# A change to a kernel

A Trainium2 kernel in raw Bass. Each change is traced through the code before it is run; then its result is given, and at the end why.

## The inputs

From the reference program:

~~~python
D_MODEL = 1024
BATCH = 1
SEQ = 1024
DEPTH = 2
DEC_BATCH = 8
DEC_SEQ = 16
PAST_LEN = 1024
CHUNK = 64
A_HEADS = 8
A_KV_HEADS = 2
A_GROUP = A_HEADS // A_KV_HEADS
HEAD_DIM = 64
A_Q = A_HEADS * HEAD_DIM
A_KV = A_KV_HEADS * HEAD_DIM
WINDOW = 128
WIN_CHUNKS = WINDOW // CHUNK
ROPE_DIM = HEAD_DIM // 4
ROPE_THETA = 500000.0
CONV_CH = D_MODEL // 2
CONV_W = 31
M_HEADS = 4
M_WIDTH = D_MODEL
M_DIM = M_WIDTH // M_HEADS
QK_CONV_W = 4
D_FF = 4 * D_MODEL
EVEN_IN = A_Q + 2 * A_KV + 2 * CONV_CH
EVEN_MIX = A_Q + CONV_CH
ODD_IN = 4 * M_WIDTH + 2 * M_HEADS
N_EVEN = (DEPTH + 1) // 2
N_ODD = DEPTH // 2
EPS = 1e-6
kernel_name = 'hybrid_streaming_swa_conformer_mlstm_step'
~~~

The reference program's inputs, by name, type and shape:

~~~text
x_prompt: float32 [1, 1024, 1024]
x_sample: float32 [8, 16, 1024]
cache_swa_k: float32 [1, 8, 128, 2, 64]
cache_swa_v: float32 [1, 8, 128, 2, 64]
state_conv: float32 [1, 8, 30, 512]
state_qk_conv: float32 [1, 8, 3, 2048]
state_mlstm_C: float32 [1, 8, 4, 256, 256]
state_mlstm_n: float32 [1, 8, 4, 256]
state_mlstm_m: float32 [1, 8, 4]
norm_mix_g: float32 [2, 1024]
norm_ffn_g: float32 [2, 1024]
norm_out_g: float32 [1024]
w_in_even: float32 [1, 1024, 1792]
attn_sink: float32 [1, 8]
conv_w: float32 [1, 31, 512]
conv_b: float32 [1, 512]
conv_ln_g: float32 [1, 512]
conv_ln_b: float32 [1, 512]
w_out_even: float32 [1, 1024, 1024]
w_in_odd: float32 [1, 1024, 4104]
qk_conv_w: float32 [1, 4, 2048]
qk_conv_b: float32 [1, 2048]
gate_b_i: float32 [1, 4]
gate_b_f: float32 [1, 4]
mlstm_norm_g: float32 [1, 1024]
w_out_odd: float32 [1, 1024, 1024]
w_ff1: float32 [2, 1024, 4096]
w_ff2: float32 [2, 4096, 1024]
~~~

## The kernel

This version passes the check below. Parts that the changes do not touch are left out, as marked.

~~~python
import concourse.bass as bass
from concourse import mybir
from contextlib import ExitStack
F32 = mybir.dt.float32
F32R = mybir.dt.float32r
ALU = mybir.AluOpType
ACT = mybir.ActivationFunctionType
AX = mybir.AxisListType.X
P = 128
D = 1024
KT = D // P
TP = 1024
NB, TB = 8, 16
T = TP + NB * TB
NT = 3
TN = T // NT
EPS = 1e-6
# ... lines 18 to 35 left out
NM = T // PH
MN = NM // NT
# ... lines 38 to 79 left out
K_ID, K_ONE, K_PERM, K_CAUS, K_BLK = range(5)
# ... lines 81 to 96 left out
def build(nc, t):
    es = ExitStack()
    with es:
        def sb(name, shape, dt=F32):
            return es.enter_context(nc.sbuf_tensor(name, shape, dt))
        def sem(name):
            return es.enter_context(nc.semaphore(name))
# ... lines 104 to 106 left out
        w_raw = sb("w_raw", [P, 2, D])
        w_hi = sb("w_hi", [P, 2, D], F32R)
        w_lo = sb("w_lo", [P, 2, D], F32R)
# ... lines 110 to 114 left out
        rbc = sb("rbc", [P, T])
        mid = sb("mid", [P, 6784])
# ... lines 117 to 119 left out
        psum = es.enter_context(nc.psum_tensor("psum", [P, 8, 512], F32))
        ident = mats[:, K_ID, :]
        ones = mats[:, K_ONE, :]
# ... lines 123 to 125 left out
            def take(*shape):
                n = 1
                for s in shape:
                    n *= s
                v = buf[:, at[0]:at[0] + n]
                at[0] += n
                if len(shape) == 2:
                    v = v.rearrange("p (a b) -> p a b", a=shape[0])
                if len(shape) == 3:
                    v = v.rearrange("p (a b c) -> p a b c", a=shape[0], b=shape[1])
                return v
            return take
        take = carve(mid)
# ... lines 139 to 144 stand in the diff
        uy = take(2, NG, UCOL)
        take = carve(high)
        qT = take(4, T)
        kT = take(T)
        v128 = take(NCH, P)
        kc = take(NB, SK)
        take = carve(high)
        hst = take(CT, NB, HP)
        take = carve(high[:, T:])
        toep = take(RING, REACH, P)
        take = carve(high[:, 5 * T:])
        shifted = take(CT * NG, REACH * PH)
        taps_rev = take(CT, CW)
        same = take(GC)
        last_u = take(CT, HP)
        take = carve(mid)
# ... lines 161 to 163 left out
        take = carve(mid)
# ... lines 165 to 172 left out
        lnsq = uy.rearrange("p a g n -> p (a g n)")[:, 0:SQ_SLOTS * TN].rearrange("p (a b) -> p a b", a=SQ_SLOTS)
# ... lines 174 to 186 left out
        take = carve(mid)
# ... lines 188 to 199 left out
        wcb = take(MH, 16)
        wch = take(16)
        mend = take(16)
        ws8 = take(NB)
        sm = take(2, 8)
        wd = take(MH * 16)
        junk = take(MD)
        Q_INT, Q_WS, Q_G, Q_EM = range(4)
        cols_in, mats_in, cs_tab_in, cache_in, hist_in = [sem(n) for n in (
            "cols_in", "mats_in", "cos_sin_in", "cache_in", "hist_in")]
        x_in = [sem(f"x_in{k}") for k in range(KT)]
        w_in = [sem(f"w_in{s}") for s in range(2)]
# ... lines 212 to 218 stand in the diff
        taps_turned, taps_out, taps_in, hist_set, state_set = [sem(n) for n in (
            "taps_turned", "taps_out", "taps_in", "hist_set", "state_set")]
        toep_done, conv_sum, conv_read, bias_done = [sem(n) for n in (
            "toep_done", "conv_sum", "conv_read", "bias_done")]
        u_in = [sem(f"u_in{j}") for j in range(CT)]
        conv_in = [sem(f"conv_in{j}") for j in range(CT)]
        conv_out = [sem(f"conv_state_out{j}") for j in range(CT)]
        ln_sq, ln_v, ln_rstd, ln_scaled, ln_y, ln_hi, ln_lo = [sem("ln_" + n) for n in (
            "sq", "var", "rstd", "scaled", "y", "hi", "lo")]
        q_staged, s_done, stat_done, m_done, p_done, t_done, pt_done, ptb_done, pe_step, pv_done, den_done, o_done, ot_done, \
            ahi_done, mixed = [sem("att_" + n) for n in (
                "staged", "scores", "stat", "max", "probs", "tr", "tr_copied", "tr_last_copied", "step", "pv", "den", "out", "out_tr",
                "hi", "mixed")]
        spilled, gates_act, gate_rows, g_out = sem("spilled"), sem("gates_act"), sem("gate_rows"), sem("gate_out")
        par_in, head_set, qconv, qsilu, osig, vtr, vcp = [sem("m_" + n) for n in (
            "par_in", "head_set", "conv", "silu", "ogate", "vtr", "vcopied")]
        qh_in = [sem(f"m_hist_in{i}") for i in range(4)]
        qh_out = [sem(f"m_hist_out{i}") for i in range(4)]
        es_done, e_done, st_done, intra_done, kw_done, ab_done, tb_done, num_done, c_done, cu_done, dn_done, ss_done, \
            sc_own, sc_done, hn_done, ht_done, mix_done = [sem("m_" + n) for n in (
                "scores", "decay", "gated", "intra", "kw", "numer", "inter_scaled", "num", "delta", "state", "den",
                "ss", "pow", "scale", "hn", "hT", "mix")]
        cs_in = [sem(f"m_cs_in{s}") for s in range(NCS)]
        cs_out = [sem(f"m_cs_out{s}") for s in range(NCS)]
        qx_done, kwm_done, csc_done, csu_done, cp_out, mix_out = [sem("m_" + n) for n in (
            "qx", "kwm", "sample_delta", "sample_state", "prompt_out", "mix_out")]
        gact_own = sem("gates_act_own")
        vc_in, v_old_out, act_step = sem("cached_values_in"), sem("v_old_out"), sem("act_step")
        piece_done, piece_out = sem("piece_done"), sem("piece_out")
        back_high, back_split = sem("back_high"), sem("back_split")
# ... lines 249 to 265 stand in the diff
            d = (p_ - p + k) // 2
            if isinstance(c, int) and not 0 <= 2 * (c - d) + p_ < UNITS:
                return None
            return (c - d if d else c), p_
        def first_two(n):
            return isinstance(n, int) and n < 2
        def is_sample(c):
            return isinstance(c, int) and c >= NCH
        def result_places(c, p):
            if is_sample(c):
                b = 2 * (c - NCH) + p
                at = slice(TP + TB * b, TP + TB * (b + 1))
                return [(h_, slice(0, 4), at, psum[h_, 6 + p, P + h_.start:P + h_.stop].rearrange(
# ... lines 279 to 289 left out
        def out3(b):
            s = 3 * (b % 2)
            return psum[:, s:s + 3, 0:TN]
        def by3(v):
            return v.rearrange("p (a b) -> p a b", a=NT)
        def gain(m, k):
            return cols[:, C_G + KT * m + k:C_G + KT * m + k + 1]
        def tok(i):
            return slice(i * TN, (i + 1) * TN)
# ... lines 299 to 328 left out
        def _(pool):
# ... lines 330 to 347 left out
            def build(n):
# ... lines 349 to 353 left out
                nc.gpsimd.tensor_tensor(
                    toep[:, n % RING, :, :].rearrange("p a (c f) -> p a c f", f=PH),
                    shifted[:, n, :].rearrange("p (a f) -> p a f", f=PH).unsqueeze(2).to_broadcast(full),
                    same.unsqueeze(1).unsqueeze(3).to_broadcast(full), ALU.mult).then_inc(toep_done, 1)
# ... lines 358 to 374 left out
            def scaled(i):
                pool.wait_ge(ln_rstd, i + 1)
                nc.gpsimd.tensor_tensor(
                    conv_tok(i), conv_tok(i),
                    by_phase(zs[:, tok(i)]).unsqueeze(1).to_broadcast([P, CT, PH, MN]), ALU.mult).then_inc(ln_scaled, 1)
            def conv_split(i):
                pool.wait_ge(ln_y, CT * (i + 1))
                pool.wait_ge(block_done, B_OUT0)
                hi, lo = [v[:, CT:2 * CT, tok(i)].rearrange("p j (m f) -> p j f m", f=PH) for v in (a_hi, a_lo)]
# ... lines 384 to 387 left out
            for i in range(NT):
                scaled(i)
            single(U_OUT0 + 1, U_OUT0)
            for i in range(NT):
# ... lines 392 to 403 left out
            def head(h, last):
# ... lines 405 to 409 left out
                for p in range(NLC + 1):
                    s = p % 2
                    pool.wait_ge(ss_done, 9 * h + (p + 1))
                    nc.gpsimd.tensor_tensor(sm[:, s, 4:5], sm[:, s, 3:4], cols[:, C_POW:C_POW + 1], ALU.add)\
# ... lines 414 to 424 left out
                            .then_inc(back_high, 1)
                        pool.wait_ge(back_high, k + 1)
                        nc.gpsimd.tensor_tensor(a_lo[:, k, :], back[:, k, :], a_hi[:, k, :].bitcast(F32),
                                                ALU.subtract).then_inc(back_split, 1)
                    if p in (1, 2):
                        head_unit(p + 7)
                    if p in (7, 8) and not last:
                        head_unit(p + 3)
            with pool.Fori(0, MH - 1) as h:
                head(h, False)
            head(MH - 1, True)
            with pool.Fori(0, 3) as i:
                for s in range(2):
# ... lines 438 to 444 stand in the diff
        def _(pe):
            mm = nc.tensor.matmul
            tr = nc.tensor.transpose
            def passes(s, k, kk, b, hi, lo, first, last):
                z = 3 * (b % 2)
                n = 0
                for w, a in ((w_hi, hi), (w_hi, lo), (w_lo, hi)):
                    for i in range(NT):
                        r = mm(psum[:, z + i, 0:TN], w[:, s, k * P:(k + 1) * P], a[:, kk, tok(i)],
                               start=first and n == 0, stop=last and n == 2)
                    n += 1
                return r
            def unit(s, units, b, free, ready=None):
                pe.wait_ge(w_split, units)
                if free is not None:
                    pe.wait_ge(evicted, free)
                for k in range(KT):
                    if ready is not None:
                        ready(k)
                    r = passes(s, k, k, b, a_hi, a_lo, k == 0, k == KT - 1)
                r.then_inc(block_done, 1)
            def aux(n, cells, done=True):
                if n >= 2:
                    pe.wait_ge(aux_read, n - 1)
                bank = 6 + n % 2
                for c in cells:
                    if len(c) == 3:
                        lo_, hi_, (a, b_, st_, sp_) = c
                        r = mm(psum[:, bank, lo_:hi_], a, b_, start=st_, stop=sp_)
                    else:
                        rows_, lo_, hi_, a = c
                        r = tr(psum[0:rows_, bank, lo_:hi_], a, ident)
# ... lines 477 to 488 stand in the diff
                unit(u0 % 2, u0 + 1, b0, b0 - 1, split_ready(base, sums))
                def chunk(c):
                    for j in range(1, FK):
                        u, b = u0 + j, b0 + j
                        unit(u % 2, 8 * c + (u + 1), b, 12 * c + (b - 1))
                    for j in range(4):
                        u = u0 + FK + j
                        pe.wait_ge(w_split, 8 * c + (u + 1))
                        for o in range(2):
                            b = b0 + FK + 2 * j + o
                            pe.wait_ge(evicted, 12 * c + (b - 1))
                            for k in range(FK):
                                if j == 0 and o == 0:
                                    pe.wait_ge(h_done, FK * c + (FK * FC * (b0 > B_GATE) + k + 1 + ONE))
                                r = passes(u % 2, FK * o + k, k, b, h_hi, h_lo, k == 0, k == FK - 1)
                            r.then_inc(block_done, 1)
                with pe.Fori(0, FC - 1) as c:
                    chunk(c)
                    unit(u0 % 2, 8 * c + (u0 + 9), b0, 12 * c + (b0 + 11))
# ... lines 508 to 515 stand in the diff
                if n == 0:
                    pe.wait_ge(aux_read, AX_KROPE)
                if g == 0:
                    pe.wait_ge(u_in[j], 16 * NG)
                pe.wait_ge(toep_done, n + 1)
                if n >= BURST:
                    pe.wait_ge(conv_read, n // 2 - 1)
                for a in range(REACH):
                    r = mm(psum[:, bank, at:at + YCOL], toep[:, n % RING, REACH - 1 - a, :], uy[:, j % 2, g, a:a + YCOL],
                           start=a == 0, stop=a == REACH - 1)
                r.then_inc(conv_sum, 1)
            def rope(n, i, b, src):
                pe.wait_ge(evicted, b + 1)
                aux(n + i, [(0, TN, (mats[:, K_PERM, :], src[:, tok(i)], True, True))])
            def flip_v(g):
                if g < 4:
                    aux(AX_V + g, [(P, P * i, P * i + P, vT[:, CH * (4 * g + i):CH * (4 * g + i) + P]) for i in range(4)])
                else:
                    aux(AX_V + g, [(TB, P * i, P * i + P,
                                    vT[:, TP + TB * (4 * g - 16 + i):TP + TB * (4 * g - 15 + i)]) for i in range(4)])
            def ln_sums(i):
                pe.wait_ge(bias_done, CT)
                aux(AX_LN + i, [(0, TN, (ones, conv_tok(i, j), j == 0, j == CT - 1)) for j in range(CT)])
            def ln_squares(i):
                pe.wait_ge(ln_sq, CT * (i + 1))
                aux(AX_SQ + i, [(0, TN, (ones, lnsq[:, (CT * i + j) % SQ_SLOTS, :], j == 0, j == CT - 1))
                                for j in range(CT)])
            def beside(u):
                def ready(k):
                    if u == 11:
                        if k == 1:
                            pe.wait_ge(conv_read, CT * NG // 2)
                        if 1 <= k < 4:
                            rope(AX_KROPE, k - 1, 8, kT)
# ... lines 550 to 560 left out
            for u in range(2, U_OUT0):
                unit(u % 2, u + 1, u, u - 1, beside(u))
# ... lines 563 to 566 left out
                for i in range(NT):
# ... lines 568 to 596 left out
            def flip(c, p):
# ... lines 598 to 604 left out
                if is_sample(c):
                    tr(psum[:, 2 + 2 * p, 0:P], pr[:, p, 0:P], ident)
                    r = tr(psum[0:TB, 2 + 2 * p, P:2 * P], pr[:, p, P:SK], ident)
                else:
                    for v in range(2):
                        for g, w, k0, _ in key_blocks(c):
                            r = tr(psum[0:w, 2 + 2 * p + g, P * v:P * v + P], pr[:, p, 192 * v + k0:192 * v + k0 + w],
                                   ident)
# ... lines 613 to 634 left out
            def flip_out(c, p):
                pe.wait_ge(o_done, 2 * c + p + 1)
                tr(psum[:, 6 + p, P:2 * P], (obs if is_sample(c) else ob)[:, p, :], ident).then_inc(ot_done, 1)
# ... lines 638 to 643 left out
            pe.wait_ge(aux_read, AX_R1)
            attention_steps(pe, step)
            pe.wait_ge(mixed, 2 * NCH + NB)
            def normed_conv(k):
                if k == CT:
                    pe.wait_ge(ln_lo, NT)
            for j in range(2):
                unit(j, U_OUT0 + j + 1, j, B_OUT0 + j - 1, None if j else normed_conv)
            with pe.Fori(1, 4) as i:
                for s in range(2):
                    unit(s, 2 * i + (U_OUT0 + s + 1), s, 2 * i + (B_OUT0 + s - 1))
            ff(U_FF0, B_FF0, KT, (AX_R1, 1))
            unit(0, U_GATE + 1, B_GATE, B_GATE - 1, split_ready(2 * KT, (AX_R2, 2)))
            for j in range(3):
                unit((U_HEAD + j) % 2, U_HEAD + j + 1, B_HEAD + j, B_HEAD + j - 1)
            pe.wait_ge(gates_act, 4)
            for g in range(3):
                aux(AX_GT + g, [(P, P * i, P * i + P, rows[:, P * (4 * g + i):P * (4 * g + i + 1)])
                                for i in range(min(4, NLC + 1 - 4 * g))])
            pe.wait_ge(gate_rows, GATE_ROWS)
            aux(AX_WC, [(0, MH * 16, (ones[0:MH, :], wd[0:MH, :], True, True))])
            pe.wait_ge(aux_read, AX_R3)
            def head(h, last):
                def turn(n, src):
                    if n >= 2:
                        pe.wait_ge(vcp, 10 * h + (n - 1))
                    for j in range(2):
                        r = tr(psum[:, 6 + n % 2, P * j:P * j + P], src(j), ident)
                    r.then_inc(vtr, 1)
                for j in range(2, 6):
                    b = B_HEAD + j
                    if j > 2:
                        unit((U_HEAD + j) % 2, 8 * h + (U_HEAD + j + 1), b, 8 * h + (b - 1))
# ... lines 677 to 683 left out
                unit((U_HEAD + 6) % 2, 8 * h + (U_HEAD + 7), b, 8 * h + (b - 1))
# ... lines 685 to 687 left out
                def piece(m):
# ... lines 689 to 698 left out
                    for k in range(KT):
                        for q, (w, a) in enumerate(((w_hi, a_hi), (w_hi, a_lo), (w_lo, a_hi))):
                            r = mm(psum[:, PIECE_BANK, 0:TN], w[:, s, k * P:(k + 1) * P], a[:, k, tok(i)],
                                   start=k == 0 and q == 0, stop=k == KT - 1 and q == 2)
                    r.then_inc(piece_done if i < 2 else block_done, 1)
                def scores(p):
# ... lines 705 to 710 left out
                    mm(psum[:, s, 0:P], ident, mats[:, K_CAUS if c < NLC else K_BLK, :], start=False, stop=True)
                    for k in range(2):
                        r = mm(psum[:, s, P:2 * P], mk[:, k, q], mq[:, k, q], start=k == 0, stop=k == 1)
                    if c < NLC:
                        for k in range(2):
                            r = tr(psum[:, s, 2 * P + P * k:3 * P + P * k], mk[:, k, q], ident)
# ... lines 717 to 742 left out
                def hidden_back(p):
# ... lines 744 to 748 left out
                    for k in range(2):
                        r = tr(psum[:, 2 + k, HT:HT + P], hn[:, p % 2, P * k:P * k + P], ident)
# ... lines 751 to 781 left out
                if not last:
# ... lines 783 to 785 left out
                    unit((U_HEAD + 2) % 2, 8 * h + (U_HEAD + 11), b, 8 * h + (b - 1))
            with pe.Fori(0, MH - 1) as h:
                head(h, False)
            head(MH - 1, True)
            pe.wait_ge(mix_done, 9 * MH + ONE)
            pe.wait_ge(csu_done, 8 * MH + ONE)
            def heads_split(k):
                if k < KT - 2:
                    pe.wait_ge(back_split, k + 1)
                else:
                    pe.wait_ge(lo_done, 3 * KT + (k - KT + 3))
            for j in range(8):
                u, b = U_OUT1 + j, B_OUT1 + j
# ... lines 799 to 804 stand in the diff
            for counted in [h_done, mix_done, csu_done, mix_out, cp_out] + cs_out + qh_out:
                dve.sem_inc(counted, ONE)
            def rest(m, k, n, src=None, g=None):
                dve.wait_ge(hi_done, n)
                src = x[:, k, :] if src is None else src
                V.scalar_tensor_tensor(out=a_lo[:, k, :], in0=src, scalar=1.0 if m is None else gain(m, k),
                                       in1=a_hi[:, k, :].bitcast(F32), op0=ALU.mult, op1=ALU.subtract)\
                    .then_inc(lo_done, 1)
            def add_squares(m, k):
                n = KT * m + k
                dve.wait_ge(sq_done, n + 1)
                q = (sq, hid)[k % 2]
                if k == 0:
                    V.tensor_copy(ssq[:, :], q).then_inc(ssq_done, 1)
                else:
# ... lines 820 to 832 stand in the diff
            def residual(b, count, k, x_ready=None):
                dve.wait_ge(block_done, count)
                if x_ready is not None:
                    dve.wait_ge(x_in[k], x_ready)
                V.tensor_tensor(by3(x[:, k, :]), out3(b), by3(x[:, k, :]), ALU.add).then_inc(evicted, 1)
            def ff(b0, m, last):
                hb = FK * FC * (b0 > B_GATE)
                def up(c, j):
                    dve.wait_ge(block_done, 12 * c + (b0 + j + 1))
                    dve.wait_ge(h_done, FK * c + (hb + j + ONE))
                    V.scalar_tensor_tensor(out=by3(hid), in0=out3(b0 + j), scalar=0.0, in1=by3(rbc[:, :]),
                                           op0=ALU.max, op1=ALU.mult).then_inc(evicted, 1)
                    dve.wait_ge(hsq_done, FK * c + (hb + j + 1))
# ... lines 846 to 849 left out
                    for k in range(KT):
                        residual(b0 + FK + k, 12 * c + (b0 + FK + k + 1), k)
                for j in range(FK):
                    up(FC - 1, j)
                for k in range(KT):
                    residual(b0 + FK + k, 12 * (FC - 1) + (b0 + FK + k + 1), k)
                    if not last:
                        rest(m, k, (m if m < 3 else m + 1) * KT + k + 1)
                    add_squares(m, k)
            dve.wait_ge(cols_in, 16)
            dve.wait_ge(mats_in, 16)
            V.memset(shifted[:, :, :], 0.0)
            V.memset(hst[:, :, :, 0:HP - HIST], 0.0)
# ... lines 863 to 868 stand in the diff
            def glu(j):
                if j > 0:
                    dve.wait_ge(u_done, j)
                project(2 * j, za)
                project(2 * j + 1, zs)
                dve.wait_ge(sig_done, j + 1)
                u = ud[:, j, :, :]
                V.tensor_tensor(u[:, :, REACH - 1:PCOL], za[:, 0:TP].rearrange("p (m s) -> p s m", s=PH),
                                zs[:, 0:TP].rearrange("p (m s) -> p s m", s=PH), ALU.mult)
                V.tensor_tensor(blocks(u)[:, :, :, REACH - 1:SCOL],
                                za[:, TP:T].rearrange("p (b h s) -> p s b h", b=NB, s=PH),
                                zs[:, TP:T].rearrange("p (b h s) -> p s b h", b=NB, s=PH), ALU.mult).then_inc(u_done, 1)
            def rope(n, dst, tile):
                for i in range(NT):
                    dve.wait_ge(aux_done, n + i + 1)
                    V.tensor_tensor(za[:, tok(i)], psum[:, 6 + (n + i) % 2, 0:TN], sin[:, tok(i)], ALU.mult)\
                        .then_inc(aux_read, 1)
                    V.tensor_tensor(dst[:, tok(i)], dst[:, tok(i)], cos[:, tok(i)], ALU.mult).then_inc(rope_done, 1)
                    dve.wait_ge(aux_read, n + i + 1)
                    dve.wait_ge(rope_done, 2 * (NT * tile + i) + 1)
                    V.tensor_tensor(dst[:, tok(i)], dst[:, tok(i)], za[:, tok(i)], ALU.add).then_inc(rope_done, 1)
            rows_v = zs[:, :]
            def centre(i):
                dve.wait_ge(aux_done, AX_LN + i + 1)
                for j in range(CT):
                    r = V.scalar_tensor_tensor(out=conv_tok(i, j), in0=by_phase(psum[:, 6 + (AX_LN + i) % 2, 0:TN]),
                                               scalar=-1.0 / (CT * P), in1=conv_tok(i, j),
                                               op0=ALU.mult, op1=ALU.add)
                r.then_inc(aux_read, 1)
            def variance(i):
                n = AX_SQ + i
                dve.wait_ge(aux_done, n + 1)
                V.tensor_scalar(rows_v[:, tok(i)], psum[:, 6 + n % 2, 0:TN], 1.0 / (CT * P), EPS,
                                ALU.mult, ALU.add).then_inc(aux_read, 1)
                dve.wait_ge(aux_read, n + 1)
                V.reciprocal(rows_v[:, tok(i)], rows_v[:, tok(i)]).then_inc(ln_v, 1)
            for j in range(CT):
                glu(j)
            project(8, kT)
            project(9, vT)
            for j in range(CT):
                dve.wait_ge(conv_out[j], 32)
            project(10, qT[:, 0, :])
            dve.wait_ge(cs_tab_in, 32)
            rope(AX_KROPE, kT, 0)
            for g in range(6):
                dve.wait_ge(aux_done, AX_V + g + 1)
                n, dst = (P, v128[:, 4 * g:4 * g + 4, :]) if g < 4 else (TB, v16[0:TB, 4 * g - 16:4 * g - 12, :])
                V.tensor_copy(dst, psum[0:n, 6 + g % 2, :].rearrange("p (a b) -> p a b", a=4)).then_inc(aux_read, 1)
            dve.wait_ge(cache_in, 16)
            dve.wait_ge(rope_done, 2 * NT)
            V.tensor_copy(kc[:, :, WIN:SK], sample(kT[:, TP:T], 0, TB)).then_inc(kc_done, 1)
            project(11, qT[:, 1, :])
            for i in range(NT):
                centre(i)
            rope(AX_Q0, qT[:, 0, :], 1)
            rope(AX_Q1, qT[:, 1, :], 2)
            project(12, qT[:, 2, :])
            for i in range(NT):
                variance(i)
            rope(AX_Q2, qT[:, 2, :], 3)
            project(13, qT[:, 3, :])
            rope(AX_Q3, qT[:, 3, :], 4)
            def stage(c, p):
                n = 2 * c + p
# ... lines 934 to 940 left out
            def maxima(c, p):
                n = 2 * c + p
                width, col = (1, 4) if is_sample(c) else (2, 2 * p)
                if is_sample(c):
                    src = psum[:, p, 0:SK].unsqueeze(1)
# ... lines 946 to 955 left out
            def denominators(c, p):
                n, width = 2 * c + p, 1 if is_sample(c) else 2
                dve.wait_ge(p_done, n + 1)
                V.tensor_tensor(st[:, p, 8:8 + width], st[:, p, 6:6 + width], st[:, p, 10:10 + width], ALU.add)\
# ... lines 960 to 963 left out
                V.reciprocal(st[:, p, 12:12 + width], st[:, p, 8:8 + width]).then_inc(den_done, 1)
            def output(c, p):
# ... lines 966 to 974 left out
                else:
                    r = V.tensor_tensor(ob[:, p, :].rearrange("p (v d) -> p v d", v=2),
                                        psum[:, 6 + p, 0:P].rearrange("p (v d) -> p v d", v=2),
                                        st[:, p, 12:14].unsqueeze(2).to_broadcast([P, 2, HD]), ALU.mult)
# ... lines 979 to 1000 left out
            dve.wait_ge(rope_done, 2 * NT * 5)
# ... lines 1002 to 1016 left out
            token_scale(AX_R1, 1)
            ff(B_FF0, 2, False)
            token_scale(AX_R2, 2)
# ... lines 1020 to 1035 left out
            V.tensor_tensor(by3(gz)[0:64], gsrc[0:64], by3(rbc[:, :])[0:64], ALU.mult).then_inc(evicted, 1)
            dve.wait_ge(evicted, B_GATE + 1)
            row(V.tensor_scalar(gt[0:64, :], gz[0:64, :], cols[0:64, C_GB:C_GB + 1], None, ALU.add))
# ... lines 1039 to 1042 left out
            row(V.tensor_tensor_scan(gb[R4, :], gp[R4, :], glf[R4, :], 0.0, ALU.mult, ALU.add))
# ... lines 1044 to 1049 left out
            row(V.tensor_tensor_scan(gm[R4, :], gd[R4, :], gz[R4, :], 0.0, ALU.add, ALU.max))
            V.tensor_tensor(mend[R4, 0:8], gb[R4, LC - 1:TP:LC], gm[R4, LC - 1:TP:LC], ALU.add)
            row(V.tensor_tensor(mend[R4, 8:16], gb[R4, TP + TB - 1:T:TB], gm[R4, TP + TB - 1:T:TB], ALU.add))
            first_values(1)
            row(V.memset(gp[R4, 0:LC], 0.0))
            row(V.tensor_copy(gp[R4, LC:TP].rearrange("p (c t) -> p c t", t=LC),
                              mend[R4, 0:7].unsqueeze(2).to_broadcast([MH, NLC - 1, LC])))
            row(V.tensor_copy(gp[R4, TP:T].rearrange("p (c t) -> p c t", t=TB),
                              m0.unsqueeze(2).to_broadcast([MH, NB, TB])))
            row(V.tensor_copy(gd[R4, 0:TP].rearrange("p (c t) -> p c t", t=LC),
                              gm[R4, LC - 1:TP:LC].unsqueeze(2).to_broadcast([MH, NLC, LC])))
            row(V.tensor_copy(gd[R4, TP:T].rearrange("p (c t) -> p c t", t=TB),
                              gm[R4, TP + TB - 1:T:TB].unsqueeze(2).to_broadcast([MH, NB, TB])))
# ... lines 1063 to 1072 left out
            row(V.tensor_tensor(wd[R4, :].rearrange("p (h i) -> p h i", h=MH), wc16[R4, :].unsqueeze(1).to_broadcast([MH, MH, 16]),
                                cols[R4, C_MH:C_MH + MH * 16].rearrange("p (h i) -> p h i", h=MH), ALU.mult))
            assert rowc[0] == GATE_ROWS
            for g in range(3):
                dve.wait_ge(aux_done, AX_GT + g + 1)
                k = min(4, NLC + 1 - 4 * g)
                V.tensor_copy(rtc[:, 4 * g:4 * g + k, :, :],
                              psum[:, 6 + (AX_GT + g) % 2, 0:P * k].rearrange("p (c q r) -> p c q r", c=k, q=4)[:, :, :, 0:MH])\
                    .then_inc(aux_read, 1)
            dve.wait_ge(aux_done, AX_WC + 1)
            V.tensor_copy(wcb[:, :, :], psum[:, 6 + AX_WC % 2, 0:MH * 16].rearrange("p (h i) -> p h i", h=MH))\
                .then_inc(aux_read, 1)
            dve.wait_ge(aux_read, AX_WC + 1)
# ... lines 1086 to 1089 left out
            def head(h, last):
# ... lines 1091 to 1100 left out
                def qk_ext(j):
# ... lines 1102 to 1106 left out
                    V.tensor_tensor(e[:, QH:QH + 2 * TN].rearrange("p (a b) -> p a b", a=2), z[:, 0:2, :],
                                    by3(rbc[:, :])[:, 0:2, :], ALU.mult)
                    V.tensor_tensor(e[:, QH + 2 * TN:QH + TP], z[:, 2, 0:TP - 2 * TN], rbc[:, 2 * TN:TP], ALU.mult)
                    V.tensor_tensor(sample(e[:, QH + TP:QEXT], QH, QH + TB), sample(z[:, 2, TP - 2 * TN:TN], 0, TB),
                                    sample(rbc[:, TP:T], 0, TB), ALU.mult).then_inc(evicted, 1)
# ... lines 1112 to 1114 left out
                    dst = mk[:, i, :] if i < 2 else mq[:, i - 2, :]
                    es_ = e[:, QH + TP:QEXT].rearrange("p (b w) -> p b w", w=QH + TB)
                    for r in range(QW):
                        w = head_par[:, H_W + QW * i + r:H_W + QW * i + r + 1]
                        for part, (o, a) in enumerate((
                                (dst[:, 0:TP], e[:, r:r + TP]),
                                (sample(dst[:, TP:T], 0, TB), es_[:, :, r:r + TB]))):
                            if r == 0:
                                V.tensor_scalar(o, a, w, head_par[:, H_B + i:H_B + i + 1], ALU.mult, ALU.add)\
                                    .then_inc(qconv, 1)
                            else:
                                dve.wait_ge(qconv, 32 * h + (8 * i + 2 * r + part - 1))
                                V.scalar_tensor_tensor(out=o, in0=a, scalar=w, in1=o, op0=ALU.mult, op1=ALU.add)\
# ... lines 1128 to 1135 left out
                V.tensor_tensor(by3(mo[:, 0, :]), out3(B_HEAD + 6), by3(rbc[:, :]), ALU.mult).then_inc(evicted, 1)
                dve.wait_ge(mix_out, 16 * h + ONE)
                def piece(m):
# ... lines 1139 to 1147 left out
                    dst = mo[:, 1, tok(i)] if j == 7 else mv[:, j - 8, tok(i)]
                    V.tensor_tensor(dst, psum[:, PIECE_BANK, 0:TN], rbc[:, tok(i)], ALU.mult)\
# ... lines 1150 to 1157 left out
                def numerator(p):
# ... lines 1159 to 1161 left out
                    V.tensor_tensor(num[:, s, 0:MA], psum[:, 2, 0:MA], tB[:, s, 0:MA], ALU.add).then_inc(num_done, 1)
# ... lines 1163 to 1170 left out
                    V.reciprocal(sm[:, s, 2:3], sm[:, s, 1:2]).then_inc(dn_done, 1)
# ... lines 1172 to 1176 left out
                def gate_out(p):
# ... lines 1178 to 1180 left out
                    dve.wait_ge(osig, 4 * h + (LC * c // TN + 2))
# ... lines 1182 to 1186 left out
                def updated(b):
# ... lines 1188 to 1190 left out
                    V.scalar_tensor_tensor(out=m, in0=m, scalar=wch[:, 8 + b:9 + b], in1=psum[:, 4:6, 0:MA],
                                           op0=ALU.mult, op1=ALU.add).then_inc(csu_done, 1)
                gated(0)
                for p in range(NLC + 1):
# ... lines 1195 to 1198 left out
                    if c < NLC:
                        dve.wait_ge(c_done, 8 * h + (c + 1))
                        V.scalar_tensor_tensor(out=cst[:, :, :], in0=cst[:, :, :], scalar=wch[:, c:c + 1],
                                               in1=psum[:, 4:6, 0:MA], op0=ALU.mult, op1=ALU.add).then_inc(cu_done, 1)
# ... lines 1203 to 1222 left out
            token_scale(AX_R3, 3)
            ff(B_FF1, 4, True)
            token_scale(AX_R4, 4)
            for k in range(KT - POOL_Y):
                V.scalar_tensor_tensor(out=x[:, k, :], in0=x[:, k, :], scalar=gain(4, k), in1=rbc[:, :],
                                       op0=ALU.mult, op1=ALU.mult).then_inc(y_done, 1)
        @block.scalar
        def _(act):
            A = nc.scalar.activation
            dma = act.dma_start
            def high_part(m, k, src=None):
                src = x[:, k, :] if src is None else src
                A(a_hi[:, k, :], src, ACT.Copy, scale=1.0 if m is None else gain(m, k)).then_inc(hi_done, 1)
            def square(m, k):
                n = KT * m + k
                if n >= 2:
                    act.wait_ge(ssq_done, n - 1)
# ... lines 1240 to 1246 stand in the diff
                    act.wait_ge(evicted, 12 * c + (b0 + j + 1))
                    A(h_hi[:, j, :], hid, ACT.Square)
                    A(hid, hid, ACT.Square).then_inc(hsq_done, 1)
                with act.Fori(0, FC) as c:
                    for j in range(FK):
                        up(c, j)
                for k in range(KT):
                    act.wait_ge(evicted, 12 * (FC - 1) + (b0 + FK + k + 1))
                    if not last:
                        high_part(m, k)
                    square(m, k)
                    if not last:
                        dma(t["x_spill"][k], x[:, k, :]).then_inc(spilled, 16)
            dma(cols[:, :], t["cols"]).then_inc(cols_in, 16)
            dma(mats[:, :, :], t["mats"]).then_inc(mats_in, 16)
            for k in range(KT):
                dma(x[:, k, :], t["x"][k]).then_inc(x_in[k], 16)
            for j in range(CT):
                dma(hst[:, j, :, HP - HIST:HP], t["conv_hist"][j]).then_inc(hist_in, 16)
            dma(kc[:, :, 0:WIN], t["kcache"]).then_inc(cache_in, 16)
            act.wait_ge(cols_in, 16)
# ... lines 1268 to 1278 stand in the diff
            act.wait_ge(pads, 1)
            for j in range(CT):
                A(blocks(ud[:, j, :, :])[:, :, :, 0:REACH - 1], hst[:, j, :, :].rearrange("p b (a s) -> p s b a", s=PH),
                  ACT.Copy).then_inc(hist_set, 1)
            def spread(j):
                act.wait_ge(evicted, 2 * j + 2)
                A(zs, zs, ACT.Sigmoid).then_inc(sig_done, 1)
                act.wait_ge(u_done, j + 1)
                act.wait_ge(pads, 2)
                act.wait_ge(hist_set, CT)
                if j >= 2:
                    act.wait_ge(conv_in[j - 2], 16 * NG)
                for g in range(NG):
                    dma(uy[:, j % 2, g, :], ud[GC * g:GC * (g + 1), j, :, :]).then_inc(u_in[j], 16)
                u = ud[:, j, :, :]
                A(last_u[:, j, :].rearrange("p (m s) -> p s m", s=PH), u[:, :, PCOL - HP // PH:PCOL], ACT.Copy)
                A(hst[:, j, :, :].rearrange("p b (a s) -> p s b a", s=PH), blocks(u)[:, :, :, SCOL - HP // PH:SCOL],
# ... lines 1296 to 1299 left out
            def gather(b):
                for m in range(BURST // 2 * b, BURST // 2 * (b + 1)):
# ... lines 1302 to 1304 left out
                    dst = uy[:, j % 2, g:g + 2, 0:NM]
                    A(dst[:, :, 0:TP // PH], src[:, :, 0:TP // PH], ACT.Copy)
                    A(dst[:, :, TP // PH:NM].rearrange("p h (b w) -> p h b w", b=NB),
# ... lines 1308 to 1313 left out
            def conv_bias(j):
                act.wait_ge(conv_in[j], 16 * NG)
                A(ud[:, j, :, 0:NM], ud[:, j, :, 0:NM], ACT.Identity, bias=cols[:, C_CB + j:C_CB + j + 1])\
# ... lines 1317 to 1336 left out
            for n in range(CT * NT):
                i, j = divmod(n, CT)
                act.wait_ge(aux_read, AX_LN + i + 1)
                if n >= SQ_SLOTS:
                    act.wait_ge(aux_done, AX_SQ + (n - SQ_SLOTS) // CT + 1)
                A(by_phase(lnsq[:, n % SQ_SLOTS, :]), conv_tok(i, j), ACT.Square).then_inc(ln_sq, 1)
            for i in range(NT):
                act.wait_ge(ln_v, i + 1)
                A(zs[:, tok(i)], zs[:, tok(i)], ACT.Sqrt).then_inc(ln_rstd, 1)
            for i in range(NT):
                act.wait_ge(ln_scaled, i + 1)
                for j in range(CT):
                    A(conv_tok(i, j), conv_tok(i, j), ACT.Silu, bias=cols[:, C_LB + j:C_LB + j + 1],
                      scale=cols[:, C_LG + j:C_LG + j + 1]).then_inc(ln_y, 1)
            def probs(c, p):
# ... lines 1352 to 1361 left out
                for v, a, w in cells:
                    A(pr[:, p, a:a + w], psum[:, p, a:a + w], ACT.Exp, bias=st[:, p, 2 + v:3 + v], scale=ATT_SCALE,
                      accum_out=st[:, p, 6 + v:7 + v])
                col = C_SINK + (4 if is_sample(c) else 2 * p)
                for v, _, _ in cells:
                    r = A(st[:, p, 10 + v:11 + v], cols[:, col + v:col + v + 1], ACT.Exp, bias=st[:, p, 2 + v:3 + v])
                r.then_inc(p_done, 1)
            def copy_first(c, p):
# ... lines 1370 to 1373 left out
                if is_sample(c):
                    A(pT[:, p, 0, :], psum[:, 2 + 2 * p, 0:P], ACT.Copy)
                    r = A(pT[0:TB, p, 1, :], psum[0:TB, 2 + 2 * p, P:2 * P], ACT.Copy)
                else:
                    w = CH if isinstance(c, int) and c == 0 else P
                    r = A(pT[0:w, p, 0:2, :], psum[0:w, 2 + 2 * p, 0:2 * P].rearrange("p (v q) -> p v q", v=2), ACT.Copy)
                r.then_inc(pt_done, 1)
            def result_high(c, p):
# ... lines 1382 to 1384 left out
                for h_, k, at, src in result_places(c, p):
                    r = A(a_hi[h_, k, at], src, ACT.Copy)
# ... lines 1387 to 1393 left out
            act.wait_ge(ln_lo, NT)
# ... lines 1395 to 1412 left out
            A(gz[32:36, :], gt[32:36, :], ACT.Abs).then_inc(gact_own, 1)
            act.wait_ge(gact_own, 1)
            A(gz[32:36, :], gz[32:36, :], ACT.Exp, scale=-1.0).then_inc(gact_own, 1)
            act.wait_ge(gact_own, 2)
            A(gz[32:36, :], gz[32:36, :], ACT.Ln, bias=1.0).then_inc(gates_act, 1)
            act.wait_ge(gate_rows, GATE_TO_EXP)
            for q in (0, 32, 96):
                r = A(rows[q:q + MH, :], rows[q:q + MH, :], ACT.Exp)
                if q:
                    r.then_inc(gates_act, 1)
            A(wc16[0:MH, :], wc16[0:MH, :], ACT.Exp).then_inc(gates_act, 1)
            dma(t["m_out"], mend[0:MH, :]).then_inc(g_out, 16)
            act.wait_ge(gate_rows, GATE_ROWS + 2)
            def head(h, last):
# ... lines 1427 to 1441 left out
                def turned(n, dst):
                    act.wait_ge(vtr, 10 * h + (n + 1))
                    A(dst, psum[:, 6 + n % 2, 0:MD], ACT.Copy).then_inc(vcp, 1)
                for i in range(4):
# ... lines 1446 to 1457 left out
                    dst = mk[:, i, :] if i < 2 else mq[:, i - 2, :]
                    A(dst, dst, ACT.Silu).then_inc(qsilu, 1)
# ... lines 1460 to 1463 left out
                A(mo[:, 0, :], mo[:, 0, :], ACT.Sigmoid).then_inc(osig, 1)
                act.wait_ge(head_set, 2 * h + 2)
                def decay(p):
                    s = p % 2
                    act.wait_ge(es_done, 9 * h + (p + 1))
                    A(eM[:, s, :], psum[:, s, 0:P], ACT.Exp, bias=rth[:, SEQ[p], Q_G:Q_G + 1]).then_inc(e_done, 1)
                def keys(c):
# ... lines 1471 to 1474 left out
                    A(kw[:, s, :], psum[:, z, 2 * P:2 * P + MD], ACT.Copy, scale=rth[:, c, Q_WS:Q_WS + 1])\
                        .then_inc(kw_done, 1)
                def inter(p):
                    s, z = p % 2, 3 if SEQ[p] < NLC else STREAM_BANK
                    act.wait_ge(ab_done, 9 * h + (p + 1))
                    A(tB[:, s, 0:MA], psum[:, z, 0:MA], ACT.Copy, scale=rth[:, SEQ[p], Q_INT:Q_INT + 1])\
                        .then_inc(tb_done, 1)
                def sumsq(p):
                    s = p % 2
                    act.wait_ge(dn_done, 27 * h + (3 * p + 3))
                    A(junk, num[:, s, 0:MD], ACT.Square, scale=sm[:, s, 2:3], accum_out=sm[:, s, 3:4])\
                        .then_inc(ss_done, 1)
                def masked_keys(b):
                    if b >= 2:
                        act.wait_ge(csc_done, 8 * h + (b - 1))
                    A(kwm[:, b % 2, :], ks, ACT.Copy, scale=ws8[:, b:b + 1]).then_inc(kwm_done, 1)
# ... lines 1491 to 1494 left out
                def ogate(m):
# ... lines 1496 to 1499 left out
                    A(mo[:, 1, tok(m)], mo[:, 1, tok(m)], ACT.Sigmoid).then_inc(osig, 1)
# ... lines 1501 to 1558 left out
            for i in range(POOL_Y):
                k = KT - POOL_Y + i
                act.wait_ge(y_pool, i + 1)
                A(x[:, k, :], x[:, k, :], ACT.Copy, scale=gain(4, k)).then_inc(y_scaled, 1)
# ... lines 1563 to 1573 left out
def _lay_out(i):
# ... lines 1575 to 1581 left out
    x = np.concatenate([i["x_prompt"][0], i["x_sample"].reshape(NB * TB, D)])
# ... lines 1583 to 1585 left out
    glu = w[:, 768:].reshape(D, 2, CT, P).transpose(0, 2, 1, 3).reshape(D, 2 * half)
    q = w[:, :512].reshape(D, 2, 4, HD).transpose(0, 2, 1, 3).reshape(D, 512)
    wo = i["w_out_even"][0]
    wo = np.concatenate([wo[:512].reshape(2, 4, HD, D).transpose(1, 0, 2, 3).reshape(512, D), wo[512:]])
# ... lines 1590 to 1596 left out
    gates = np.zeros((D, P), w.dtype)
    gates[:, 0:MH] = w[:, 4 * D:4 * D + MH]
    gates[:, 32:32 + MH] = w[:, 4 * D + MH:]
    heads = w[:, :4 * D].reshape(D, 4, MH, MD)[:, [2, 1, 0, 3]].transpose(0, 2, 1, 3).reshape(D, 4 * D)
# ... lines 1601 to 1619 left out
    c[:, C_POW] = MD * EPS
# ... lines 1621 to 1638 left out
    cos, sin = np.ones((P, T), np.float32), np.zeros((P, T), np.float32)
# ... lines 1640 to 1663 left out
def _put_back(r):
    import numpy as np
    y = r["y"].reshape(D, T).T
    out = [y[:TP][None], y[TP:].reshape(NB, TB, D)]
# ... lines 1668 to 1671 left out
    def from_heads(v):
# ... lines 1673 to 1676 left out
        return v.reshape(v.shape[:-4] + (2 * D,))
    qp = from_heads(r["qk_p"]).reshape(1, 1, QH, 2 * D)
    qs = from_heads(r["qk_s"]).reshape(1, NB, QH, 2 * D)
# ... lines 1680 to 1703 left out
~~~

## The check

Each version is built for the chip and then run in the instruction-level simulator with its race detector on. The run must end, and the outputs must be finite and agree with the reference within bounds. A version can fail by a data race, a semaphore race, a deadlock, NaN or inf, wrong values, a read of memory that it has not written, or a refusal by the build. The simulator fills memory that was never written with NaN and refuses most reads of bytes that still belong to an earlier tile.

## Change 1, to the kernel above

~~~diff
--- before.py
+++ after.py
@@ -139,6 +139,7 @@
         ssq = take(T)
         sq = take(T)
         hid = take(T)
+        scale9 = mid[:, 6760:6760 + T // P]
         take = carve(low)
         ud = take(CT, PH, UCOL)
         vT = take(T)
@@ -212,7 +213,8 @@
         split_step, w_high, w_split = sem("split_step"), sem("w_high"), sem("w_split")
         block_done, evicted = sem("block_done"), sem("evicted")
         sq_done, ssq_done = sem("sq_done"), sem("ssq_done")
-        aux_done, aux_read, rsum_done, rbc_done = [sem(n) for n in ("aux_done", "aux_read", "rsum_done", "rbc_done")]
+        aux_done, aux_read, rsum_done = [sem(n) for n in ("aux_done", "aux_read", "rsum_done")]
+        root_done, diag_done = sem("root_done"), sem("diag_done")
         hi_done, lo_done, hsq_done, h_done = [sem(n) for n in ("hi_done", "lo_done", "hsq_done", "h_done")]
         pads, sig_done, u_done, rope_done, kc_done, kv_out = [sem(n) for n in (
             "pads", "sig_done", "u_done", "rope_done", "kc_done", "kv_out")]
@@ -249,17 +251,20 @@
         mix_back = [sem(f"mix_back{h}") for h in range(MH)]
         y_done, y_pool, y_scaled, y_out = sem("y_done"), sem("y_pool"), sem("y_scaled"), sem("y_out")
         block = es.enter_context(nc.Block())
-        AX_R0, AX_KROPE, AX_V = 0, 3, 6
-        AX_LN = 12
+        RS = 1 + NT
+        AX_R0 = 0
+        AX_KROPE = AX_R0 + RS
+        AX_V = AX_KROPE + NT
+        AX_LN = AX_V + 6
         AX_Q0, AX_Q1 = AX_LN + NT, AX_LN + 2 * NT
         AX_SQ = AX_Q1 + NT
         AX_Q2, AX_Q3 = AX_SQ + NT, AX_SQ + 2 * NT
         AX_R1 = AX_Q3 + NT
-        AX_R2 = AX_R1 + NT
-        AX_GT = AX_R2 + NT
+        AX_R2 = AX_R1 + RS
+        AX_GT = AX_R2 + RS
         AX_WC = AX_GT + 3
         AX_R3 = AX_WC + 1
-        AX_R4 = AX_R3 + NT
+        AX_R4 = AX_R3 + RS
         UNITS = 2 * NCH + NB
         def earlier(c, p, k):
             p_ = (p - k) % 2
@@ -438,7 +443,7 @@
                     u = U_OUT1 + 2 + s
                     split(u % 2, i + (u // 2 + 1), 2 * i + (u + 1), 2 * i + (B_OUT1 + s + 1))
             ff(U_FF1, B_FF1)
-            pool.wait_ge(rbc_done, 5)
+            pool.wait_ge(aux_read, AX_R4 + RS)
             for k in range(KT - POOL_Y, KT):
                 nc.gpsimd.tensor_tensor(x[:, k, :], x[:, k, :], rbc[:, :], ALU.mult).then_inc(y_pool, 1)
         @block.tensor
@@ -477,12 +482,17 @@
                 r.then_inc(aux_done, 1)
             def token_sums(n, m):
                 pe.wait_ge(ssq_done, KT * (m + 1))
+                aux(n, [(i, i + 1, (ssq[:, P * i:P * (i + 1)], ones[:, 0:1], True, True)) for i in range(T // P)])
+            def token_rows(n, m):
                 for i in range(NT):
-                    aux(n + i, [(0, TN, (ones, ssq[:, tok(i)], True, True))])
+                    pe.wait_ge(diag_done, NT * m + i + 1)
+                    aux(n + 1 + i, [(0, TN, (ones, ssq[:, tok(i)], True, True))])
             def split_ready(base, sums=None):
                 def ready(k):
-                    if sums and k == KT - 2:
+                    if sums and k == KT - 3:
                         token_sums(*sums)
+                    if sums and k == KT - 1:
+                        token_rows(*sums)
                     pe.wait_ge(lo_done, base + k + 1)
                 return ready
             def ff(u0, b0, base, sums):
@@ -508,8 +518,12 @@
                 chunk(FC - 1)
             pe.wait_ge(mats_in, 16)
             unit(0, 1, 0, None, split_ready(0))
-            token_sums(AX_R0, 0)
-            unit(1, 2, 1, None)
+            def first_sums(k):
+                if k == 4:
+                    token_sums(AX_R0, 0)
+                if k == 6:
+                    token_rows(AX_R0, 0)
+            unit(1, 2, 1, None, first_sums)
             def conv(n):
                 j, g = divmod(n, NG)
                 bank, at = 6 + n % BURST // 2, 256 * (n % 2)
@@ -799,6 +813,7 @@
                 unit(u % 2, u + 1, b, b - 1, heads_split if j == 0 else None)
             ff(U_FF1, B_FF1, 3 * KT + 2, (AX_R3, 3))
             token_sums(AX_R4, 4)
+            token_rows(AX_R4, 4)
         @block.vector
         def _(dve):
             V = nc.vector
@@ -820,13 +835,22 @@
                     dve.wait_ge(ssq_done, n)
                     V.tensor_tensor(ssq[:, :], ssq[:, :], q, ALU.add).then_inc(ssq_done, 1)
             def token_scale(n, m):
+                dve.wait_ge(aux_done, n + 1)
+                V.tensor_scalar(scale9, psum[:, 6 + n % 2, 0:T // P], 1.0 / D, EPS, ALU.mult, ALU.add)\
+                    .then_inc(aux_read, 1)
+                dve.wait_ge(aux_read, n + 1)
+                V.reciprocal(scale9, scale9).then_inc(rsum_done, 1)
+                dve.wait_ge(root_done, m + 1)
+                three = [P, NT, P]
                 for i in range(NT):
-                    dve.wait_ge(aux_done, n + i + 1)
-                    V.tensor_scalar(rbc[:, tok(i)], psum[:, 6 + (n + i) % 2, 0:TN], 1.0 / D, EPS, ALU.mult, ALU.add)\
-                        .then_inc(aux_read, 1)
-                dve.wait_ge(aux_read, n + NT)
-                V.reciprocal(rbc[:, :], rbc[:, :]).then_inc(rsum_done, 1)
-                dve.wait_ge(rbc_done, m + 1)
+                    V.tensor_tensor(ssq[:, tok(i)].rearrange("p (a b) -> p a b", a=NT),
+                                    ident.unsqueeze(1).to_broadcast(three),
+                                    scale9[:, NT * i:NT * (i + 1)].unsqueeze(2).to_broadcast(three), ALU.mult)\
+                        .then_inc(diag_done, 1)
+                for i in range(NT):
+                    dve.wait_ge(aux_done, n + 2 + i)
+                    V.tensor_copy(rbc[:, tok(i)], psum[:, 6 + (n + 1 + i) % 2, 0:TN]).then_inc(aux_read, 1)
+                dve.wait_ge(aux_read, n + RS)
             def project(b, dst):
                 dve.wait_ge(block_done, b + 1)
                 V.tensor_tensor(by3(dst), out3(b), by3(rbc[:, :]), ALU.mult).then_inc(evicted, 1)
@@ -863,6 +887,7 @@
             V.tensor_reduce(same, ident.rearrange("p (c f) -> p c f", f=PH), AX, ALU.add).then_inc(pads, 1)
             for k in range(KT):
                 rest(0, k, k + 1)
+            for k in range(KT):
                 add_squares(0, k)
             V.memset(ud[:, :, :, 0:REACH - 1], 0.0).then_inc(pads, 1)
             token_scale(AX_R0, 0)
@@ -1240,7 +1265,7 @@
                 A((sq, hid)[k % 2], x[:, k, :], ACT.Square).then_inc(sq_done, 1)
             def root(m):
                 act.wait_ge(rsum_done, m + 1)
-                A(rbc[:, :], rbc[:, :], ACT.Sqrt).then_inc(rbc_done, 1)
+                A(scale9, scale9, ACT.Sqrt).then_inc(root_done, 1)
             def ff(b0, m, last):
                 hb = FK * FC * (b0 > B_GATE)
                 def up(c, j):
@@ -1268,11 +1293,12 @@
             for k in range(KT):
                 act.wait_ge(x_in[k], 16)
                 high_part(0, k)
+            for k in range(KT):
                 square(0, k)
             act.wait_ge(lo_done, KT)
             act.wait_ge(sq_done, KT)
             root(0)
-            act.wait_ge(rbc_done, 1)
+            act.wait_ge(aux_read, AX_R0 + RS)
             dma(cos, t["cos"]).then_inc(cs_tab_in, 16)
             dma(sin, t["sin"]).then_inc(cs_tab_in, 16)
             act.wait_ge(hist_in, 16 * CT)
~~~

### Trace

1. The diff, in order.
 - `scale9 = mid[:, 6760:6769]`: nine columns at the tail of the 6784-column `mid`.
 - `rbc_done` is replaced by `root_done` and `diag_done`.
 - `RS = 1 + NT = 4`, and all `AX_*` numbers are rebuilt with it.
 - Pool's final wait becomes `aux_read, AX_R4 + RS`.
 - `token_sums` makes nine one-column matmuls; new `token_rows` makes three row matmuls. `split_ready` calls them at k=5 and k=7.
 - `first_sums` puts both inside unit 1, and the PE tail gains `token_rows(AX_R4, 4)`.
 - `token_scale` is rewritten around `scale9`, diagonals in `ssq`, and a copy to `rbc`.
 - `add_squares(0, k)` and `square(0, k)` move to loops of their own.
 - `root` acts on `scale9`, and the ACT wait before the cos/sin loads becomes `aux_read >= 4`.

2. Shapes and values. T=1152, TN=384, T//P=9. Each sum is `mm(psum[:, bank, i:i+1], ssq[:, 128i:128i+128], ones[:, 0:1])`, with K=128, M=128, N=1. The output partition is the token within block i and the value is its sum over partitions. The nine groups share a bank, each with start and stop both true. A later start clears bits and not data, as the Trainium skill's PSUM page states, and no group resumes. The diagonal view for i=2 is `ssq[:, 768:1152]` as [128,3,128], multiplied by `scale9[:, 6:9]` broadcast. Ones times that gives the scale at each token. Operands are SBUF fp32 and the values are right.

3. Are `ssq` and `scale9` ordered? DVE overwrites `ssq` only after `aux_done >= n+1`, which the last sum matmul raises. The row matmul i waits `diag_done >= 3m+i+1`. The next `tensor_copy(ssq)` follows `token_scale`, which has waited `aux_done >= n+4`. The reciprocal waits `aux_read >= n+1`; ACT waits `rsum_done`; DVE waits `root_done >= m+1`. These chains close. The other owners of `mid[6760:6769]` are partly in omitted carves, so overlap with that tail cannot be fully settled from the print.

4. Can the new waits cycle? For m=0, ACT issues all high parts and then the squares. DVE runs eight `rest` calls, then eight additions. PE in unit 1 reaches k=4 and waits `ssq_done >= 8`, needing no PE event. At k=6 it waits `diag_done >= 1`, which needs sum n=0, already issued. In the later units the sums at k=5 need `ssq_done >= 8(m+1)`, supplied by DVE work behind residuals already computed. The rows at k=7 need the diagonals. There `lo_done` for k=7 comes before `token_scale` in DVE order. No cycle appears.

5. The numbering by hand, old to new: AX_R0 0 to 0; AX_KROPE 3 to 4; AX_V 6 to 7; AX_LN 12 to 13. Counts for `aux_read`: the first scale gives 1+3=4 and the K rope gives 3, total 7. This matches AX_V=7, so counts agree with numbers. Parity, however, has changed for AX_V.

6. Does every reader compute its bank from the full number? `token_scale` reads `6 + n % 2` and `6 + (n + 1 + i) % 2`, both matching `aux`. `rope` reads `6 + (n + i) % 2`. `centre` uses `(AX_LN + i) % 2`, `variance` uses `n % 2`, the gate copies use `(AX_GT + g) % 2` and `AX_WC % 2`. These follow the shift. The V copy does not: `dve.wait_ge(aux_done, AX_V + g + 1)` is followed by `psum[0:n, 6 + g % 2, :]`.

7. Follow that read. PE's `flip_v(g)` calls `aux(AX_V + g, ...)`, writing bank `6 + (7+g) % 2`:
 - g=0: PE writes bank 7, DVE reads bank 6.
 - g=1: PE writes bank 6, DVE reads bank 7.
 - g=3: PE writes bank 6, DVE reads bank 7.
 - g=5: PE writes bank 6, DVE reads bank 7.
 With the old AX_V=6 the two expressions agreed. Now every V group is read from the other bank.

8. Does any wait nevertheless order these accesses? DVE's g=0 read of bank 6 waits `aux_done >= 8`, reached when number 7 completes. PE's next flip, number 8, waits `aux_read >= 7` and writes bank 6. That value is reached by the three K-rope reads, before DVE's g=0 copy increments it to 8. Nothing therefore orders PE's write of bank 6 for number 8 against DVE's g=0 read of bank 6. The same holds for g=1: DVE reads bank 7 after `aux_done >= 9`, while number 9 writes bank 7 after `aux_read >= 8`, given by the g=0 copy and not the g=1 copy. This is an unordered write and read of the same bank and partitions, all four quadrants. The Trainium skill's PSUM page says TensorE writing beside a VectorE read in one bank and quadrant is a collision, whatever the columns.

9. What would happen if the accesses missed each other in time? If it came before number 8's writes, the g=0 copy would take bank 6 as rope number 6 left it in columns 0:384, with `uy` convolution results or never-written words beyond. `v128` would hold no values of V group 0. Wrong data, or a read of memory that was never written, would follow. YCOL's definition is omitted, so how much of the tail earlier convolutions wrote is not settled.

10. Remaining places. Pool's final wait of `AX_R4 + 4` matches the last `rbc` copy's `aux_read`. ACT's `aux_read >= 4` covers the first scale, and replaces a count that `root` raised. `conv(0)` waits `aux_read >= AX_KROPE` = 4, which protects banks 6 and 7 from the last row copies.

11. Forecast. The V copies keep a bank formula valid only for an even AX_V, and AX_V becomes 7. The missing order between PE's flip g+1 and DVE's copy g exists on every schedule, so a race is the likeliest first report. An unwritten PSUM tail or wrong V values rank behind it.

Verdict before the run: it fails with a data race (chance of passing: 3 in 100).

### Result

The version failed with a data race.

~~~text
PsumBankConflict: PSUM bank conflict (core 0): DVE READ(psum) and the earlier PE WRITE(psum) both use PSUM bank 6, partitions 0-31, and nothing orders them: the earlier instruction is PE instruction #1011 and engine DVE is only synchronized with PE instructions through #1007.
Prior Instruction I-2098 :  PE Matmult out=[dt.float32@psum_set+3456:[[4096, 128], [1, 128]]] in=[dt.float32@mats_set:[[640, 128], [1, 128]], dt.float32@low_set+6208:[[9792, 128], [1, 128]]] start_tensor_calc=True stop_tensor_calc=True is_transpose=True tile_size=(128, 128) tile_position=(0, 0)  update:S[aux_done]++1
Current Instruction I-8472 : DVE TensorCopy wait:S[aux_done]>=8 out=[dt.float32@high_set+5760:[[9289, 128], [1, 512]]] in=[dt.float32@psum_set+3072:[[4096, 128], [1, 512]]]  update:S[aux_read]++1
~~~

## Trying a fix

Steps 5 to 8 found this fault. The DVE TensorCopy waiting for `aux_done` >= 8 is V group 0 with `AX_V` = 7. It reads bank 6 (psum_set+3072), while PE instruction #1011 is a V transpose to bank 6 and DVE is synchronized only through #1007. The copy must take its bank from `AX_V + g`, as `aux` does.

~~~diff
--- before.py
+++ after.py
@@ -940,5 +940,5 @@
                 dve.wait_ge(aux_done, AX_V + g + 1)
                 n, dst = (P, v128[:, 4 * g:4 * g + 4, :]) if g < 4 else (TB, v16[0:TB, 4 * g - 16:4 * g - 12, :])
-                V.tensor_copy(dst, psum[0:n, 6 + g % 2, :].rearrange("p (a b) -> p a b", a=4)).then_inc(aux_read, 1)
+                V.tensor_copy(dst, psum[0:n, 6 + (AX_V + g) % 2, :].rearrange("p (a b) -> p a b", a=4)).then_inc(aux_read, 1)
             dve.wait_ge(cache_in, 16)
             dve.wait_ge(rope_done, 2 * NT)
~~~

With the patched bank, copy g reads what transpose number 7+g wrote, and the next write to that bank, number 9+g, waits `aux_read` >= 8+g, which copy g supplies. All other printed readers already use the full number, and no count moves. The remaining risk is a second fault that the race hid: another owner of `scale9`'s columns in a left-out carve, or a parity assumed in a left-out line. Both are less likely than a pass. Chance of passing: 82 in 100.

The patched version passed the check.

The run confirms that taking the copy's bank from `AX_V + g` lets the whole check pass; the check found no second fault behind the race, and the patched version was not run on a chip. The patch cures the fault: each copy now reads the bank that its transposes wrote. It adds no wait, and gives up no overlap and no part of the change. The printed code shows no other place to mend.

## Why change 1 failed

The rule that decides the case is that the order `aux` gives holds per bank: its wait on `aux_read` protects a read only if the reader reads the bank that the same number picks. In the passing kernel `AX_V` was even, so `g % 2` equalled `(AX_V + g) % 2`. The rule follows from the code of `aux`; the message reports the order that is missing. A chip would be harmed (not run): even without overlap the copy would take the wrong bank.

The trace in hindsight. The trace's forecast of a race was right. Steps 6 to 8 decided it and hold: the unshifted `6 + g % 2`, the bank lists, and number 8's wait of `aux_read >= 7`. Step 3 left the overlap of `scale9` with other owners of `mid` open because carves are left out, and step 4 rests partly on left-out lines around the later scales. The patched version passes with both unchanged, so the simulator objects to neither; that settles nothing about a chip. What step 9 says of bank 6 beyond the rope columns was not shown, since the checker stopped first. Its sentence that `v128` would hold no values of V group 0 goes too far: the g=1 copy reads bank 7, where number 7 left group 0's values, and puts them in group 1's places unless number 9 has overwritten them. The trace named no second independent fault; its wrong V values share the cause that the repair removes.

To carry over. When a change renumbers a shared sequence whose parity picks a PSUM bank, recompute the bank on the writing and the reading side of every user, above all readers that use a local index such as `g % 2` in place of the full number.
